# RG-LRU gate products packed as 64-row matmuls, with weight rounding moved to GpSimd and the layer-start work reordered

A Trainium2 kernel in Tile, reviewed for correctness before it was run.

## The reference

~~~python
import functools
import jax, jax.numpy as jnp
from jax import lax
import numpy as np
D_MODEL = 1024
BATCH = 1
SEQ = 128
DEPTH = 2
DEC_BATCH = 1
DEC_SEQ = 256
PAST_LEN = 128
GRID_W = 64
N_HEADS = 8
HEAD_DIM = 64
ATTN_W = N_HEADS * HEAD_DIM
NA_KH = 8
NA_KW = 16
POOL_WINDOWS = (2, 4, 8, 16)
N_POOL = 4
POOL_GRP = 128
POOL_W = N_POOL * POOL_GRP
LRU_W = 512
LRU_BLOCKS = 8
LRU_BLK = LRU_W // LRU_BLOCKS
LRU_C = 8.0
CONV_W = 4
N_BRANCH = 3
FF_HIDDEN = -(-8 * D_MODEL // (3 * 256)) * 256
SPLITS = (POOL_W, POOL_W + ATTN_W, POOL_W + 2 * ATTN_W, POOL_W + 3 * ATTN_W,
          POOL_W + 3 * ATTN_W + LRU_W, POOL_W + 3 * ATTN_W + 2 * LRU_W)
IN_W = POOL_W + 3 * ATTN_W + 2 * LRU_W + N_BRANCH * D_MODEL
Q_BLOCK = 128
EPS = 1e-6
NEG_INF = -1e30
ATTN_SCALE = HEAD_DIM ** -0.5
kernel_name = "hybrid_flow_pool_na_rglru_step"
def rmsnorm(x, g):
    xf = x.astype(jnp.float32)
    y = xf * lax.rsqrt(jnp.mean(xf * xf, axis=-1, keepdims=True) + EPS)
    return (y * g.astype(jnp.float32)).astype(x.dtype)
def pool_branch(up, pool_w, pool_scale):
    b, l, _ = up.shape
    xg = up.astype(jnp.float32).reshape(b, l, N_POOL, POOL_GRP)
    s = jnp.concatenate([jnp.zeros((b, 1, N_POOL, POOL_GRP), jnp.float32),
                         jnp.cumsum(xg, axis=1)], axis=1)
    t = jnp.arange(l)[:, None]
    half = jnp.array(POOL_WINDOWS, jnp.int32)[None, :] // 2
    lo = jnp.clip(t - half, 0, l)
    hi = jnp.clip(t + half, 0, l)
    g = jnp.arange(N_POOL)[None, :]
    cnt = (hi - lo).astype(jnp.float32)[None, :, :, None]
    d = (s[:, hi, g] - s[:, lo, g]) / cnt - xg
    y = jnp.einsum('blgc,gcd->blgd', d, pool_w.astype(jnp.float32)).reshape(b, l, POOL_W)
    return (y * pool_scale.astype(jnp.float32)).astype(up.dtype)
def context_attention(q, k, v):
    b, l, h, d = q.shape
    nb = l // Q_BLOCK
    qb = q.reshape(b, nb, Q_BLOCK, h, d).transpose(1, 0, 2, 3, 4)
    def one_block(qi):
        s = jnp.einsum('bqhd,bkhd->bhqk', qi, k).astype(jnp.float32) * ATTN_SCALE
        p = jax.nn.softmax(s, axis=-1).astype(v.dtype)
        return jnp.einsum('bhqk,bkhd->bqhd', p, v)
    o = lax.map(one_block, qb)
    return o.transpose(1, 0, 2, 3, 4).reshape(b, l, h, d)
def neighborhood_attention(q, k, v, ck, cv, rpb):
    b, l, h, d = q.shape
    rows = l // GRID_W
    w = GRID_W
    kh = min(NA_KH, rows)
    qg = q.reshape(b, rows, w, h, d)
    kg = k.reshape(b, rows, w, h, d)
    vg = v.reshape(b, rows, w, h, d)
    r = jnp.arange(rows)
    row0 = jnp.clip(r - kh // 2, 0, rows - kh)
    ridx = row0[:, None] + jnp.arange(kh)[None, :]
    kb = kg[:, ridx].reshape(b, rows, kh * w, h, d)
    vb = vg[:, ridx].reshape(b, rows, kh * w, h, d)
    cidx = jnp.arange(w)
    col0 = jnp.clip(cidx - NA_KW // 2, 0, w - NA_KW)
    col_ok = (cidx[None, :] >= col0[:, None]) & (cidx[None, :] < col0[:, None] + NA_KW)
    mask = jnp.broadcast_to(col_ok[:, None, :], (w, kh, w)).reshape(w, kh * w)
    dr = ridx - r[:, None] + (NA_KH - 1)
    dc = jnp.clip(cidx[None, :] - cidx[:, None], -(NA_KW - 1), NA_KW - 1) + (NA_KW - 1)
    bias = rpb[:, dr[:, None, :, None], dc[None, :, None, :]]
    bias = bias.reshape(h, rows, w, kh * w).astype(jnp.float32)
    s_lat = jnp.einsum('brqhd,brkhd->bhrqk', qg, kb).astype(jnp.float32) * ATTN_SCALE + bias
    s_lat = jnp.where(mask, s_lat, NEG_INF)
    s_ctx = jnp.einsum('brqhd,bkhd->bhrqk', qg, ck).astype(jnp.float32) * ATTN_SCALE
    p = jax.nn.softmax(jnp.concatenate([s_lat, s_ctx], axis=-1), axis=-1).astype(v.dtype)
    p_lat, p_ctx = p[..., :kh * w], p[..., kh * w:]
    o = (jnp.einsum('bhrqk,brkhd->brqhd', p_lat, vb)
         + jnp.einsum('bhrqk,bkhd->brqhd', p_ctx, cv))
    return o.reshape(b, l, h, d)
def linear_scan(a, bx, h0, reverse):
    def comb(left, right):
        return (left[0] * right[0], right[0] * left[1] + right[1])
    a_cum, b_cum = lax.associative_scan(comb, (a, bx), axis=1, reverse=reverse)
    return a_cum * h0[:, None, :] + b_cum
def rglru_branch(ux, conv_w, conv_b, wa, ba, wx, bx, lam, h0f, h0b):
    b, l, _ = ux.shape
    lpad = CONV_W // 2
    xp = jnp.pad(ux, ((0, 0), (lpad, CONV_W - 1 - lpad), (0, 0)))
    xc = conv_b
    for j in range(CONV_W):
        xc = xc + conv_w[j] * xp[:, j:j + l]
    xf = xc.astype(jnp.float32)
    xb = xf.reshape(b, l, LRU_BLOCKS, LRU_BLK)
    rg = jax.nn.sigmoid(jnp.einsum('blnc,encd->eblnd', xb, wa.astype(jnp.float32)).reshape(2, b, l, LRU_W)
                        + ba.astype(jnp.float32)[:, None, None, :])
    ig = jax.nn.sigmoid(jnp.einsum('blnc,encd->eblnd', xb, wx.astype(jnp.float32)).reshape(2, b, l, LRU_W)
                        + bx.astype(jnp.float32)[:, None, None, :])
    log_a = LRU_C * rg * jax.nn.log_sigmoid(lam.astype(jnp.float32))[:, None, None, :]
    a = jnp.exp(log_a)
    inp = jnp.sqrt(-jnp.expm1(2.0 * log_a)) * ig * xf[None]
    hf = linear_scan(a[0], inp[0], h0f, False)
    hb = linear_scan(a[1], inp[1], h0b, True)
    return hf, hb
def block(x, mod, attn_fn, h0f, h0b, g1, g2, w_in, pool_w, pool_scale, conv_w, conv_b,
          wa, ba, wx, bx, lam, w_branch, w_out, w_ff_in, w_ff_out):
    b, l, _ = x.shape
    sh1, sc1, gt1, sh2, sc2, gt2 = jnp.split(mod, 6, axis=-1)
    h = rmsnorm(x, g1) * (1 + sc1) + sh1
    u = h @ w_in
    u_pool, u_q, u_k, u_v, u_x, u_y, u_g = jnp.split(u, SPLITS, axis=-1)
    q = u_q.reshape(b, l, N_HEADS, HEAD_DIM)
    k = u_k.reshape(b, l, N_HEADS, HEAD_DIM)
    v = u_v.reshape(b, l, N_HEADS, HEAD_DIM)
    y_a = pool_branch(u_pool, pool_w, pool_scale)
    y_b = attn_fn(q, k, v).reshape(b, l, ATTN_W)
    hf, hb = rglru_branch(u_x, conv_w, conv_b, wa, ba, wx, bx, lam, h0f, h0b)
    y_c = ((hf + hb) * jax.nn.gelu(u_y.astype(jnp.float32))).astype(x.dtype)
    br = jnp.stack([y_a, y_b.astype(x.dtype), y_c], axis=2)
    proj = jnp.einsum('blnw,nwd->blnd', br, w_branch)
    gates = jax.nn.sigmoid(u_g.astype(jnp.float32)).reshape(b, l, N_BRANCH, D_MODEL)
    merged = jnp.sum(gates * proj.astype(jnp.float32), axis=2).astype(x.dtype)
    x = x + gt1 * (merged @ w_out)
    h2 = rmsnorm(x, g2) * (1 + sc2) + sh2
    fg, fu = jnp.split(h2 @ w_ff_in, 2, axis=-1)
    x = x + gt2 * ((jax.nn.silu(fg) * fu) @ w_ff_out)
    return x, k, v, hf, hb
def setup_inputs(seed: int = 0) -> dict:
    key = jax.random.key(seed)
    ks = jax.random.split(key, 32)
    f32 = jnp.float32
    nrm = lambda k, shape, s: jax.random.normal(k, shape, f32) * s
    u = jax.random.uniform(ks[21], (DEPTH, 2, LRU_W), f32, minval=0.9, maxval=0.999)
    p = u ** (1.0 / LRU_C)
    lam = jnp.log(p) - jnp.log1p(-p)
    return {
        "x_prompt": nrm(ks[0], (BATCH, SEQ, D_MODEL), 1.0),
        "x_sample": nrm(ks[1], (DEC_BATCH, DEC_SEQ, D_MODEL), 1.0),
        "cache_k": nrm(ks[2], (DEC_BATCH, DEPTH, PAST_LEN, N_HEADS, HEAD_DIM), 1.0),
        "cache_v": nrm(ks[3], (DEC_BATCH, DEPTH, PAST_LEN, N_HEADS, HEAD_DIM), 1.0),
        "state_lru": nrm(ks[4], (DEC_BATCH, DEPTH, 2, LRU_W), 0.5),
        "c": nrm(ks[5], (DEC_BATCH, D_MODEL), 1.0),
        "c_ctx": nrm(ks[6], (D_MODEL,), 1.0),
        "w_mod": nrm(ks[7], (DEPTH, D_MODEL, 6 * D_MODEL), 0.5 * D_MODEL ** -0.5),
        "b_mod": nrm(ks[8], (DEPTH, 6 * D_MODEL), 0.01),
        "g_norm1": 1.0 + nrm(ks[9], (DEPTH, D_MODEL), 0.05),
        "g_norm2": 1.0 + nrm(ks[10], (DEPTH, D_MODEL), 0.05),
        "w_in": nrm(ks[11], (DEPTH, D_MODEL, IN_W), D_MODEL ** -0.5),
        "pool_w": nrm(ks[12], (DEPTH, N_POOL, POOL_GRP, POOL_GRP), POOL_GRP ** -0.5),
        "pool_scale": 1.0 + nrm(ks[13], (DEPTH, POOL_W), 0.05),
        "na_rpb": nrm(ks[14], (DEPTH, N_HEADS, 2 * NA_KH - 1, 2 * NA_KW - 1), 0.1),
        "lru_conv_w": nrm(ks[15], (DEPTH, CONV_W, LRU_W), CONV_W ** -0.5),
        "lru_conv_b": nrm(ks[16], (DEPTH, LRU_W), 0.01),
        "lru_wa": nrm(ks[17], (DEPTH, 2, LRU_BLOCKS, LRU_BLK, LRU_BLK), LRU_BLK ** -0.5),
        "lru_ba": nrm(ks[18], (DEPTH, 2, LRU_W), 0.01),
        "lru_wx": nrm(ks[19], (DEPTH, 2, LRU_BLOCKS, LRU_BLK, LRU_BLK), LRU_BLK ** -0.5),
        "lru_bx": nrm(ks[20], (DEPTH, 2, LRU_W), 0.01),
        "lru_lambda": lam,
        "w_branch": nrm(ks[22], (DEPTH, N_BRANCH, ATTN_W, D_MODEL), ATTN_W ** -0.5),
        "w_out": nrm(ks[23], (DEPTH, D_MODEL, D_MODEL), D_MODEL ** -0.5),
        "w_ff_in": nrm(ks[24], (DEPTH, D_MODEL, 2 * FF_HIDDEN), D_MODEL ** -0.5),
        "w_ff_out": nrm(ks[25], (DEPTH, FF_HIDDEN, D_MODEL), FF_HIDDEN ** -0.5),
        "g_final": 1.0 + nrm(ks[26], (D_MODEL,), 0.05),
    }
def reference(x_prompt, x_sample, cache_k, cache_v, state_lru, c, c_ctx, w_mod, b_mod,
              g_norm1, g_norm2, w_in, pool_w, pool_scale, na_rpb, lru_conv_w, lru_conv_b,
              lru_wa, lru_ba, lru_wx, lru_bx, lru_lambda, w_branch, w_out, w_ff_in, w_ff_out,
              g_final):
    lws = [(g_norm1[l], g_norm2[l], w_in[l], pool_w[l], pool_scale[l], lru_conv_w[l], lru_conv_b[l],
            lru_wa[l], lru_ba[l], lru_wx[l], lru_bx[l], lru_lambda[l], w_branch[l], w_out[l],
            w_ff_in[l], w_ff_out[l]) for l in range(DEPTH)]
    xc = x_prompt
    n_ctx = x_prompt.shape[0]
    h0 = jnp.zeros((n_ctx, LRU_W), jnp.float32)
    ks_out, vs_out, hs_out = [], [], []
    for l in range(DEPTH):
        mod_ctx = jax.nn.silu(c_ctx) @ w_mod[l] + b_mod[l]
        xc, k, v, hf, hb = block(xc, mod_ctx, context_attention, h0, h0, *lws[l])
        ks_out.append(k)
        vs_out.append(v)
        hs_out.append(jnp.stack([hf[:, -1], hb[:, 0]], axis=1).astype(x_prompt.dtype))
    xs = x_sample
    for l in range(DEPTH):
        mod_lat = (jax.nn.silu(c) @ w_mod[l] + b_mod[l])[:, None, :]
        attn = functools.partial(neighborhood_attention, ck=cache_k[:, l], cv=cache_v[:, l], rpb=na_rpb[l])
        xs, _, _, _, _ = block(xs, mod_lat, attn,
                               state_lru[:, l, 0].astype(jnp.float32),
                               state_lru[:, l, 1].astype(jnp.float32), *lws[l])
    y_prompt = rmsnorm(xc, g_final)
    y_sample = rmsnorm(xs, g_final)
    new_cache_k = jnp.stack(ks_out, axis=1)
    new_cache_v = jnp.stack(vs_out, axis=1)
    new_state_lru = jnp.stack(hs_out, axis=1)
    return (y_prompt, y_sample, new_cache_k, new_cache_v, new_state_lru)
_drawn_inputs = setup_inputs
def setup_inputs(seed=0):
    import zlib
    import numpy as np
    out = dict(_drawn_inputs(seed))
    spreads = {}
    factors = {'cache_k': 8.832,
     'g_norm2': 2.788,
     'pool_scale': 5.259,
     'na_rpb': 64.0,
     'lru_ba': 38.669,
     'lru_bx': 8.0,
     'cache_v': 3.764}
    for name, (base, spread) in spreads.items():
        noise = np.random.default_rng([zlib.crc32(name.encode()), seed]).standard_normal(out[name].shape)
        drawn = base * np.exp(spread * noise) if base else spread * noise
        out[name] = __import__('jax').numpy.asarray(drawn.astype(out[name].dtype))
    for name, factor in factors.items():
        out[name] = (out[name] * factor).astype(out[name].dtype)
    return out
~~~

## The kernel before

This version passed the check below.

Parts that the change does not touch are left out, as marked.

~~~python
from contextlib import ExitStack
import numpy as np
import concourse.bass as bass
import concourse.tile as tile
from concourse import mybir
from concourse.masks import make_identity
F32 = mybir.dt.float32
F32R = mybir.dt.float32r
BF16 = mybir.dt.bfloat16
AF = mybir.ActivationFunctionType
OP = mybir.AluOpType
AX = mybir.AxisListType
L = 2
D = 1024
KD = D // 128
NC_, NL = 128, 256
NT = NC_ + NL
LW = NT + 2
FF = 2816
KF = FF // 128
SEG = ((0, 128), (128, 256))
SEGP = ((0, 128), (130, 256))
EPS = 1e-6
NEG = -1e30
PAR = {}
_o = 0
for _n, _w in (("g1", 8), ("g2", 8), ("bm", 48), ("ps", 4), ("cw", 16), ("cb", 4),
               ("ba2", 16), ("lam", 8), ("st", 8)):
    PAR[_n] = (_o, _w)
    _o += _w
PARW = _o
NPAR = L * PARW + 24
FIRST0 = (0, 1, 2, 3, 16, 17)
HW_ = 448
NU_S = NT + 2
PX = (16, 152)
WN = (8, 1, 1, 3)
MR = ((0.7, 2.3, 1.8, 0.3, 1.3, 1.1, 0.1), (0.6, 0.8, 0.8, 0.3, 1.3, 0.7, 0))
def chunk_order():
    o = []
    for l in range(L):
        ms = [0, 1, 2, 3, 16, 17, 18, 19, 20, 21, 22, 23]
        if l == 0:
            ms = [m for m in ms if m not in FIRST0]
        o += [("in", l, m, 8) for m in ms]
        o += [("pw", l, 0, 4)]
        for b in (0, 2, 1):
            o += [("in", l, 24 + b * 8, 8)]
            for d in range(8):
                if b == 0 and d in (2, 6):
                    o += [("lru", l, d // 4, 8)]
                if d < 7:
                    o += [("in", l, 25 + b * 8 + d, 8)]
                o += [("br", l, b * 8 + d, 4)]
            if b == 0:
                o += [("vw", l, j, 8) for j in range(4)]
                for p in range(4):
                    o += [("in", l, 4 + p, 8), ("in", l, 8 + p, 8)]
        o += [("wo", l, d, 8) for d in range(8)]
        for i in range(KF):
            o += [("fi", l, 2 * i, 8), ("fi", l, 2 * i + 1, 8)]
        for d in range(8):
            o += [("fo", l, 3 * d, 8), ("fo", l, 3 * d + 1, 8), ("fo", l, 3 * d + 2, 6)]
    return o
def build(nc, A):
    outs = {
        "y": nc.dram_tensor("out_y", (3, 128, D), F32, kind="ExternalOutput").ap(),
        "k": nc.dram_tensor("out_k", (L, 4, 128, 128), F32, kind="ExternalOutput").ap(),
        "v": nc.dram_tensor("out_v", (L, 4, 128, 128), F32, kind="ExternalOutput").ap(),
        "s": nc.dram_tensor("out_s", (L, 128, 8), F32, kind="ExternalOutput").ap(),
    }
    with tile.TileContext(nc) as tc, ExitStack() as ctx:
        emit(ctx, tc, A, outs)
def emit(ctx, tc, A, outs):
    nc = tc.nc
    V, S, G, T, Q = nc.vector, nc.scalar, nc.gpsimd, nc.tensor, nc.sync
    cp = ctx.enter_context(tc.tile_pool(name="cp", bufs=1))
    wp = ctx.enter_context(tc.tile_pool(name="wp", bufs=4))
    hp = ctx.enter_context(tc.tile_pool(name="hp", bufs=60))
    sp = ctx.enter_context(tc.tile_pool(name="sp", bufs=12))
    pp = ctx.enter_context(tc.tile_pool(name="pp", bufs=8, space=bass.MemoryType.PSUM))
    ctx.enter_context(tc.manual_schedule())
    def heap(name, dt=F32):
        return hp.tile([128, HW_], dt, name=name, tag="t", align_bytes=256)
    def psum(name="ps"):
        return pp.tile([128, 512], F32, name=name, tag="ps")
    def small(name, w=8):
        return sp.tile([128, w], F32, name=name, tag="s")
    par = cp.tile([128, NPAR], F32, name="par")
    Q.dma_start(out=par, in_=A["par"])
    xt = [cp.tile([128, NT], F32, name=f"x{d}") for d in range(KD)]
# ... lines 92 to 101 left out
    cth = cp.tile([128, 16], F32, name="cth")
    S.activation(cth, cfm, AF.Tanh, scale=0.5)
    V.scalar_tensor_tensor(cth, cth, 1.0, cfm, op0=OP.add, op1=OP.mult)
    V.tensor_scalar(sAh[0][:, :, 0:2], cth.rearrange("p (k s) -> p k s", s=2), 0.5, None, op0=OP.mult)
    ident = cp.tile([128, 128], F32, name="ident")
    make_identity(nc, ident)
    onec = cp.tile([128, 1], F32, name="onec")
    V.memset(onec, 1.0 / D)
    mhalf = cp.tile([128, 3], F32, name="mhalf")
    V.memset(mhalf, -0.5)
    sel = cp.tile([128, 2], F32, name="sel")
    V.tensor_reduce(sel, ident.rearrange("p (g r) -> p r g", r=32)[:, 0:2], axis=AX.X, op=OP.add)
    edge = cp.tile([128, 4, 2, 8], F32, name="edge")
    cmask = cp.tile([128, 64], F32, name="cmask")
    def build_consts():
        ti = small("ti")
        G.iota(ti, pattern=[[1, 8]], base=0, channel_multiplier=0, allow_small_or_imprecise_dtypes=True)
        for g in range(4):
            h = float(1 << g)
            V.tensor_scalar(edge[:, g, 0], ti, h, None, op0=OP.add)
            V.tensor_scalar(edge[:, g, 1], ti, -1.0, 2 * h - 1, op0=OP.mult, op1=OP.add)
            yield
        V.tensor_scalar(edge[:, :, 1], edge[:, :, 1], 1.0, None, op0=OP.max)
# ... lines 125 to 137 left out
    dpall = cp.tile([128, L, 8 * 4], F32, name="dpall")
# ... lines 139 to 171 left out
    modv = [cp.tile([128, 6, 8, 2], F32, name=f"modv{l}") for l in range(L)]
# ... lines 173 to 179 left out
    crow = cp.tile([128, 2, D], F32, name="crow")
    def load_crow():
        Q.dma_start(out=crow, in_=A["crow"].unsqueeze(0).to_broadcast([128, 2, D]))
    def silu_crow():
        for s in range(2):
            t = wp.tile([128, D], F32, name="crt", tag="wm", bufs=2, align_bytes=512)
            S.activation(t, crow[:, s], AF.Tanh, scale=0.5)
            V.scalar_tensor_tensor(crow[:, s], t, 1.0, crow[:, s], op0=OP.add, op1=OP.mult)
    mod_order = []
    for l in range(L):
        for comp in (1, 0, 2, 4, 3, 5):
            if l > 0 or comp > 1:
                mod_order += [(l, comp, d) for d in range(8)]
    mst = {"dma": 0, "run": 0, "t": {}}
    def mod_dma(n):
        while mst["dma"] < min(n, len(mod_order)):
            l, comp, d = mod_order[mst["dma"]]
            t = wp.tile([128, D], F32, name="wm", tag="wm", bufs=2, align_bytes=512)
# ... lines 198 to 200 left out
    def mod_step():
# ... lines 202 to 210 left out
        j = wp.tile([128, D], BF16, name="junk", tag="junk", bufs=1, align_bytes=512)
# ... lines 212 to 221 left out
    def mod_until(l, comp):
        want = 2 * mod_order.index((l, comp, 7)) + 2
        while mst["run"] < want:
            mod_step()
    order = chunk_order()
    NH = 6
    NR = 6
    ws = {"dma": 0, "cv": 0, "lo": 0, "use": 0, "raw": {}, "w": {}}
    def w_dma(n):
        while ws["dma"] < min(n, len(order)):
            kind, l, m, nk = order[ws["dma"]]
            t = wp.tile([128, 8, 128], F32, name="raw", tag="raw", bufs=NR, align_bytes=512)
            if kind == "fo":
                src = A["fo"][l, m // 3][:, (m % 3) * 8:(m % 3) * 8 + nk]
            else:
                src = A[kind][l, m]
            Q.dma_start(out=t[:, :nk], in_=src)
            ws["raw"][ws["dma"]] = t
            ws["dma"] += 1
    def w_hi(n):
        while ws["cv"] < min(n, len(order)):
            i = ws["cv"]
            if i - ws["lo"] > 1:
                w_lo1()
            w_dma(i + 1)
            nk = order[i][3]
            r = ws["raw"].pop(i)
            hi = wp.tile([128, 8, 128], F32R, name="whi", tag="whi", bufs=NH, align_bytes=512)
            S.activation(hi[:, :nk], r[:, :nk], AF.Copy)
            ws["w"][i] = (r, hi)
            ws["cv"] += 1
    def w_lo1():
        i = ws["lo"]
        nk = order[i][3]
        r, hi = ws["w"][i]
        lo = wp.tile([128, 8, 128], F32R, name="wlo", tag="wlo", bufs=NH, align_bytes=512)
        V.tensor_tensor(lo[:, :nk], r[:, :nk], hi[:, :nk].bitcast(F32), op=OP.subtract)
        ws["w"][i] = (hi, lo)
        ws["lo"] += 1
    def w_lo(n):
        n = min(n, len(order))
        while ws["lo"] < n:
            w_hi(ws["lo"] + 1)
            w_lo1()
    def w_get(kind, l, m):
        i = ws["use"]
        assert order[i][:3] == (kind, l, m), (order[i], kind, l, m)
        ws["use"] += 1
        w_lo(i + 1)
        return ws["w"].pop(i)
    def w_ahead(done, full=False):
        n = ws["use"] + NH - done
        w_lo(min(ws["cv"], n))
        w_hi(n)
        if full or done > 2:
            w_lo(n if full or done > 3 else n - 1)
        w_dma(min(n + NR, ws["lo"] + NR))
    def mm3(ps, w, k, mv, start, stop, n=NT):
        hi, lo = w
        T.matmul(ps[:, :n], hi[:, k], mv[0][:, :n], start=start, stop=False)
        T.matmul(ps[:, :n], lo[:, k], mv[0][:, :n], start=False, stop=False)
        T.matmul(ps[:, :n], hi[:, k], mv[1][:, :n], start=False, stop=stop)
    def split_from(src, n=NT, scale=1.0, name="s"):
        hi, lo = heap(name + "h", F32R), heap(name + "l", F32R)
        S.activation(hi[:, :n], src, AF.Copy, scale=scale)
        if isinstance(scale, float) and scale == 1.0:
            V.tensor_tensor(lo[:, :n], src, hi[:, :n].bitcast(F32), op=OP.subtract)
        else:
            V.scalar_tensor_tensor(lo[:, :n], src, scale, hi[:, :n].bitcast(F32), op0=OP.mult, op1=OP.subtract)
        return hi, lo
    def split_g(put, src, n=NT, scale=1.0, name="s"):
        hi, lo = heap(name + "h", F32R), heap(name + "l", F32R)
        S.activation(hi[:, :n], src, AF.Copy, scale=scale)
        yield
        if isinstance(scale, float) and scale == 1.0:
            V.tensor_tensor(lo[:, :n], src, hi[:, :n].bitcast(F32), op=OP.subtract)
        else:
            V.scalar_tensor_tensor(lo[:, :n], src, scale, hi[:, :n].bitcast(F32), op0=OP.mult, op1=OP.subtract)
        put((hi, lo))
    def putter(dct, key):
# ... lines 302 to 305 left out
    side = []
    lazy = []
    def tick():
        for g in list(evq):
            if next(g, "end") == "end":
                evq.remove(g)
        if lazy:
            push(lazy.pop(0))
    def flush():
        while evq or lazy:
            tick()
    def push(e):
        if next(e, "end") != "end":
            evq.append(e)
    def side_step(n=1):
        for _ in range(n):
# ... lines 322 to 326 left out
    def after(units=1.0):
        macc[0] += modr[0] * units
        while macc[0] >= 1:
            mod_step()
            macc[0] -= 1
    def job(mems, mv, evac, units=1.0, full=False):
        wl = [[w_get(*key[:3]) + (key[3],) for key in mem] for mem in mems]
        w_ahead(sum(len(m) for m in mems), full)
        pss = [psum() for _ in mems]
        nk = sum(c[2] for c in wl[0])
        if len(mems) > 1:
            for k in range(nk):
# ... lines 339 to 353 left out
    xs = {}
    def prep_x(l, which, d, shift=True):
        sc, sh = (1, 0) if which == 1 else (4, 3)
        hi, lo = heap("xsh", F32R), heap("xsl", F32R)
# ... lines 358 to 367 left out
        xs[d] = (hi, lo)
    def sq_add(d, add=True):
        sq = heap("sq")
        S.activation(sq[:, :NT], xt[d], AF.Square)
# ... lines 372 to 399 left out
    def stats2(rs):
        R = psum("R")
# ... lines 402 to 404 left out
        return R
    def normed(l, which, R, mv):
        sc, sh = (1, 0) if which == 1 else (4, 3)
        hs = {}
# ... lines 409 to 412 left out
        def affine(d):
            if d < KD:
                h = hs[d]
                if d % 2 == 0:
                    V.tensor_scalar(h[:, 0:128], h[:, 0:128], modv[l][:, sc, d, 0:1], modv[l][:, sh, d, 0:1],
                                    op0=OP.mult, op1=OP.add)
                for s, (o, n) in enumerate(SEG):
                    if s or d % 2:
                        S.activation(h[:, o:o + n], h[:, o:o + n], AF.Identity,
                                     scale=modv[l][:, sc, d, s:s + 1], bias=modv[l][:, sh, d, s:s + 1])
        for d in range(3):
            mult(d)
        for d in range(2):
            affine(d)
        for d in range(KD):
            mult(d + 3)
            affine(d + 2)
            mv.append(split_from(hs.pop(d)[:, :NT], name="h"))
            yield
    def undo(ps, Rs):
        sm = small("shw")
        V.tensor_copy(sm[:, 0:2], ps[:, NT:NT + 2])
        t = heap("un")
        V.tensor_tensor(t[:, :NT], ps[:, :NT], Rs[:, :NT], op=OP.mult)
        return t, sm
    def first_group(l, which, keys, evs, kst):
        wl = [w_get(*key[:3]) for key in keys]
        w_ahead(len(keys))
        pss = [psum() for _ in keys]
        rs = R = None
        mv = []
        for k in range(KD):
            for g in range(len(keys)):
                mm3(pss[g], wl[g], k, xs[k], k == 0, k == KD - 1, n=NU_S)
            if k == kst:
                rs = stats1()
            if k == kst + 1:
                R = stats2(rs)
        xs.clear()
        Rs = heap("Rs")
        S.activation(Rs[:, :NT], R[:, :NT], AF.Copy)
        for i, _ in enumerate(normed(l, which, R, mv)):
            pass
        w_ahead(0)
        for ps, ev in zip(pss, evs):
            lazy.append(ev(undo(ps, Rs)))
        return mv
    def seg_copy(dst, offs, src):
        for s, ((o, n), b) in enumerate(zip(SEG, offs)):
            if isinstance(src, tuple):
                S.activation(dst[:, b:b + n], src[0][:, o:o + n], AF.Identity, bias=src[1][:, s:s + 1])
            else:
                S.activation(dst[:, b:b + n], src[:, o:o + n], AF.Copy)
    def branch_pool(l, g, up, y):
        h = 1 << g
# ... lines 468 to 481 left out
        yield from split_g(putter(y, ("pd", g)), dt[:, :NT], name="pd")
    def pool_proj(l, y):
        w = w_get("pw", l, 0)
        w_ahead(1)
        def ev(g, ps):
            yield from split_g(putter(y, (0, g)), ps[:, :NT], scale=P("ps", l, g), name="ya")
        for g in range(4):
            ps = psum()
            mm3(ps, w, g, y.pop(("pd", g)), True, True)
            push(ev(g, ps))
    def branch_conv(l, c, xp, y):
        t = heap("cv")
        S.activation(t[:, :LW], xp[:, 0:LW], AF.Identity, scale=P("cw", l, c), bias=P("cb", l, c))
        yield
        for j in range(1, 4):
            V.scalar_tensor_tensor(t[:, :LW], xp[:, j:j + LW], P("cw", l, j * 4 + c), t[:, :LW],
                                   op0=OP.mult, op1=OP.add)
        yield
        yield from split_g(lambda v: y.update({("xc", c): (t, v)}), t[:, :LW], n=LW, name="xc")
    def lru_gates(l, c, w, y):
        q = dpar[l]
        xc, mv = y.pop(("xc", c))
        for e in range(2):
            pa, px = psum(), psum()
            mm3(pa, w, (c % 2) * 4 + e * 2, mv, True, True, n=LW)
            mm3(px, w, (c % 2) * 4 + e * 2 + 1, mv, True, True, n=LW)
            def ev(pa, px, i, e):
                n = slice(0, LW)
                th, ti, t2 = heap("th"), heap("ti"), heap("t2")
                S.activation(th[:, n], pa[:, n], AF.Tanh, scale=0.5, bias=q[:, i:i + 1])
                S.activation(ti[:, n], px[:, n], AF.Tanh, scale=0.5, bias=q[:, 8 + i:9 + i])
                C, C2 = q[:, 16 + i:17 + i], q[:, 24 + i:25 + i]
                S.activation(t2[:, n], th[:, n], AF.Tanh, scale=C2, bias=C2)
                S.activation(th[:, n], th[:, n], AF.Exp, scale=C, bias=C)
                yield
                V.scalar_tensor_tensor(ti[:, n], ti[:, n], 1.0, xc[:, n], op0=OP.add, op1=OP.mult)
                V.scalar_tensor_tensor(t2[:, n], th[:, n], 1.0, t2[:, n], op0=OP.add, op1=OP.mult)
                V.scalar_tensor_tensor(th[:, n], t2[:, n], 2.0, t2[:, n], op0=OP.subtract, op1=OP.mult)
                yield
                S.activation(t2[:, n], t2[:, n], AF.Identity, scale=-1.0, bias=1.0)
                y["lru", c, e] = (t2, th, ti)
            push(ev(pa, px, e * 4 + c, e))
    def branch_lru_scan(l, y):
        for c in range(4):
            for e in range(2):
                a, nb, gi = y["lru", c, e]
                S.activation(nb[:, :LW], nb[:, :LW], AF.Sqrt, scale=-0.25)
        yield
        st = cp.tile([128, 4, 2], F32, name=f"st{l}")
        pend = []
        def pend_step():
            for g in list(pend):
                if next(g, "end") == "end":
                    pend.remove(g)
        for c in range(4):
            hs = []
            for e in range(2):
                a, nb, gi = y.pop(("lru", c, e))
                V.tensor_tensor(gi[:, :LW], gi[:, :LW], nb[:, :LW], op=OP.mult)
                hf = heap("hf")
                for s, ((o, n), (po, _)) in enumerate(zip(SEG, SEGP)):
                    init = 0.0 if s == 0 else P("st", l, e * 4 + c)
                    A_, B_, O_ = a[:, po:po + n], gi[:, po:po + n], hf[:, o:o + n]
                    if e == 1:
                        A_, B_, O_ = A_[:, ::-1], B_[:, ::-1], O_[:, ::-1]
                    V.tensor_tensor_scan(O_, A_, B_, init, op0=OP.mult, op1=OP.add)
                G.tensor_copy(st[:, c, e:e + 1], hf[:, 127:128] if e == 0 else hf[:, 0:1])
                hs.append(hf)
                pend_step()
                yield
            yc = hs[0]
            V.tensor_tensor(yc[:, :NT], yc[:, :NT], hs[1][:, :NT], op=OP.add)
            V.tensor_tensor(yc[:, :NT], yc[:, :NT], y.pop(("gy", c))[:, :NT], op=OP.mult)
            pend.append(split_g(putter(y, (2, c)), yc[:, :NT], name="yc"))
            pend_step()
        while pend:
            yield
            pend_step()
        G.dma_start(out=outs["s"][l], in_=st.rearrange("p c e -> p (c e)"))
    def load_attn(l, y, p):
        for h in (2 * p, 2 * p + 1):
            t = heap("bias")
            rpb = A["rpb"]
            for rr in range(2):
# ... lines 566 to 568 left out
                G.dma_start(out=t[rr * 64:(rr + 1) * 64, :384].rearrange("p (r c) -> p r c", r=6), in_=src)
            y["bias", h] = t
        t = heap("ckv")
        G.dma_start(out=t[:, :256].rearrange("p (a c) -> p a c", a=2), in_=A["ckv"][l, p])
        y["ckv", p] = t
    def mask_bias(y, p):
        for h in (2 * p, 2 * p + 1):
            t = y["bias", h][:, :384].rearrange("p (r c) -> p r c", r=6)
            V.tensor_tensor(t, t, cmask.unsqueeze(1).to_broadcast([128, 6, 64]), op=OP.add)
    def branch_attn(l, y):
        def scores(p, qt):
            ss = [psum("sc") for _ in range(2)]
            q, k, ck = y["q", p], y["k", p], y["ckv", p]
            parts = [(slice(0, 256), k, slice(128, 384), 128 + qt * 128), (slice(256, 384), ck, slice(0, 128), 128 + qt * 128)]
            if qt == 0:
                parts.append((slice(384, 512), k, slice(0, 128), 0))
            for o_, m, c_, qo in parts:
                for hh in range(2):
                    r = slice(64 * hh, 64 * hh + 64)
                    T.matmul(ss[hh][:, o_], q[r, qo:qo + 128], m[r, c_], start=True, stop=True)
            return ss
        def soft_a(s, h, qt):
# ... lines 591 to 593 left out
            prs = [pr, m]
            S.activation(pr[:, 256:384], s[:, 256:384], AF.Copy)
            if qt == 0:
                pc = heap("pc")
                S.activation(pc[:, :128], s[:, 384:512], AF.Copy)
                prs.append(pc)
            V.tensor_reduce(m[:, 0:n], s[:, 256:256 + n * 128].rearrange("p (a c) -> p a c", a=n),
                            axis=AX.X, op=OP.max)
            r4 = dict(r=4)
            V.tensor_tensor_reduce(pr[:, 0:256].rearrange("p (r c) -> p r c", **r4),
                                   s[:, 0:256].rearrange("p (r c) -> p r c", **r4),
                                   y["bias", h][:, bo:bo + 256].rearrange("p (r c) -> p r c", **r4)[:, :, ::-1],
                                   op0=OP.add, op1=OP.max, scale=1.0, scalar=m[:, 0:1], accum_out=m[:, 0:1])
            V.tensor_scalar(m[:, 2:2 + n], m[:, 0:n], -1.0, None, op0=OP.mult)
            return prs
# ... lines 609 to 659 left out
        while i < nu + 7 or pend:
# ... lines 661 to 691 left out
            yield
    def ev_pool(l, g, y):
        def f(ps):
            t = heap("up")
# ... lines 696 to 700 left out
        return f
    def ev_ux(l, c, y):
        def f(ps):
            t = heap("xp")
# ... lines 705 to 727 left out
    def ev_values(l, y, pss):
        vv = [heap("vv") for _ in range(4)]
        for t in range(3):
# ... lines 731 to 736 left out
            if t < 2:
                yield
    def ev_gate(th):
        def f(ps):
            t = heap("tg")
# ... lines 742 to 745 left out
        return f
    def ev_branch(th, bi, d, mg, mo):
        def f(ps):
            t = th.pop(0)
# ... lines 750 to 797 left out
    def start(y):
        wmt, wk = {}, {}
        def load_mod(comp, dp, tag):
            for kh in range(2):
                t = wp.tile([128, 4, 256], F32, name="w0", tag=tag, bufs={"raw": NR, "wm": 2}.get(tag, NH), align_bytes=512)
# ... lines 803 to 820 left out
        def first_mod():
# ... lines 822 to 854 left out
            yield
        def mod_sel(comp, dp, sb):
            ps = psum("mt")
            for j in range(2):
# ... lines 859 to 872 left out
        for j2 in range(2):
            t = wmt[j2] = wp.tile([128, 8, 128], F32, name="w0", tag="raw", bufs=NR, align_bytes=512)
# ... lines 875 to 924 left out
        rs = Rs = None
        ts, un = [], []
        for k in range(KD):
            if k + 1 < KD:
# ... lines 929 to 932 left out
            if k == 6:
                rs = stats1()
            prod(k, 0, range(1 if k == 0 else 0, 3))
            if k == 0:
                next(fm)
                next(fm)
            if k in (1, 2, 4):
                dp = (k + 2) // 2
                mod_sel(1, dp, sb)
                preps(dp)
            if k == 6:
                R = stats2(rs)
                Rs = heap("Rs")
                S.activation(Rs[:, :NT], R[:, :NT], AF.Copy)
                for d in range(KD):
                    t = heap("h")
                    for s, (o, n) in enumerate(SEG):
                        V.scalar_tensor_tensor(t[:, o:o + n], xt[d][:, o:o + n], modv[0][:, 1, d, s:s + 1],
                                               Rs[:, o:o + n], op0=OP.mult, op1=OP.mult)
                    ts.append(t)
            if k == 7:
                raw7 = ws["raw"][0]
                w_lo(1)
                sb = mod_acc(0, 1)
                mod_sel(0, 0, sb0)
            prod(k, 1)
            if k in (0, 1, 3):
                sb = mod_acc(1, (k + 3) // 2)
            if k == 6:
                sb0 = mod_acc(0, 0)
        w7 = w_get("in", 0, 18)
        sb0 = mod_acc(0, 2)
        for ps in pss:
            t = heap("un")
            V.tensor_tensor(t[:, :NT], ps[:, :NT], Rs[:, :NT], op=OP.mult)
            un.append(t)
        p7 = psum()
        for k in range(KD):
            mm3(p7, w7, k, xs[k], k == 0, k == KD - 1)
            if k == 3:
                mod_sel(0, 1, sb)
                sb = mod_acc(0, 3)
                w_lo(2)
                mod_sel(0, 2, sb0)
            if k == 5:
                mod_sel(0, 3, sb)
        xs.clear()
        sb = sb0 = None
        mv = []
        sh0 = modv[0][:, 0]
        V.tensor_copy(sAh[0][:, :, 0:2], sh0)
        for d in range(KD):
            hi, lo = heap("hh", F32R), heap("hl", F32R)
            for s, (o, n) in enumerate(SEG):
                S.activation(hi[:, o:o + n], ts[d][:, o:o + n], AF.Identity, bias=sh0[:, d, s:s + 1])
            for s, (o, n) in enumerate(SEG):
                V.scalar_tensor_tensor(lo[:, o:o + n], ts[d][:, o:o + n], sh0[:, d, s:s + 1],
                                       hi[:, o:o + n].bitcast(F32), op0=OP.add, op1=OP.subtract)
            mv.append((hi, lo))
        ts = None
        t = heap("un")
        V.tensor_tensor(t[:, :NT], p7[:, :NT], Rs[:, :NT], op=OP.mult)
        un.append(t)
        fb = [psum("fb") for _ in range(3)]
        for k0 in (0, 4):
            for hf in range(3):
                for j in range(4):
                    k = k0 + j
                    n = 384 if hf < 2 else 128
                    T.matmul(fb[hf][32 * j:32 * j + 32, 0:n], sAh[0][:, k],
                             wk.pop((k, hf))[:, :n] if hf < 2 else raw7[:, k],
                             start=k < 4, stop=k >= 4, skip_group_check=True)
        raw7 = None
        sAh.clear()
        sb = [heap("mb") for _ in range(3)]
        for hf in range(3):
            n = 384 if hf < 2 else 128
            S.activation(sb[hf][:, :n], fb[hf][:, :n], AF.Copy)
        ps = psum("mt")
        for g in range(7):
            T.matmul(ps[:, 2 * g:2 * g + 2], sb[g // 3][:, (g % 3) * 128:(g % 3) * 128 + 128], sel,
                     start=True, stop=True)
        shw = cp.tile([128, 14], F32, name="shw0")
        V.tensor_copy(shw, ps[:, 0:14])
        evs = [ev_pool(0, g, y) for g in range(4)] + [ev_ux(0, c, y) for c in range(3)]
        for g, ev in enumerate(evs):
            lazy.append(ev((un[g], shw[:, 2 * g:2 * g + 2])))
        load_crow()
        w_ahead(0)
        return mv
    for l in range(L):
        y = {}
        if l == 0:
            mv = start(y)
            todo = [19, 20, 21, 22, 23]
        else:
            mv = first_group(l, 1, [("in", l, m) for m in range(4)], [ev_pool(l, g, y) for g in range(4)], 2)
            modr[0] = MR[l][6]
            todo = [16, 17, 18, 19, 20, 21, 22, 23]
        def win(m, ev, **kw):
            job([[("in", l, m, 8)]], mv, ev, **kw)
        for m in todo:
            win(m, ev_pool(l, m, y) if m < 4 else ev_ux(l, m - 16, y) if m < 20 else ev_uy(l, m - 20, y))
        def qkv(p):
            if p < 3:
                load_attn(l, y, p + 1)
            win(4 + p, ev_qkv(l, "q", p, y))
            win(8 + p, ev_qkv(l, "k", p, y))
        def values_job():
            pss = [psum("vt") for _ in range(3)]
            for j in range(4):
                hi, lo = [t.rearrange("p (a b) m -> p a (b m)", a=2) for t in w_get("vw", l, j)]
                w_ahead(1)
                for kk in range(2):
                    k = 2 * j + kk
                    for t in range(3):
                        xh, xl = [m[:, 128 * t:128 * t + 128] for m in mv[k]]
                        T.matmul(pss[t], xh, hi[:, kk], start=k == 0, stop=False)
                        T.matmul(pss[t], xl, hi[:, kk], start=False, stop=False)
                        T.matmul(pss[t], xh, lo[:, kk], start=False, stop=k == KD - 1)
                tick()
                side_step()
                after()
            push(ev_values(l, y, pss))
        while lazy:
            tick()
        tick()
        pool_proj(l, y)
        mg, mo, th = {}, {}, []
        lw = None
        for bi, b in enumerate((0, 2, 1)):
            if b == 2:
                while (2, 3) not in y:
                    side_step()
            modr[0] = MR[l][bi]
            if b == 1:
                while side:
                    side_step()
                    tick()
            win(24 + b * 8, ev_gate(th), units=0.67)
            for d in range(8):
                if b == 0 and d in (2, 6):
                    lw = w_get("lru", l, d // 4)
                if b == 0 and d in (2, 4, 6):
                    lru_gates(l, d // 2 - 1, lw, y)
                if d < 7:
                    win(25 + b * 8 + d, ev_gate(th), units=0.67)
                job([[("br", l, b * 8 + d, 4)]], [y[b, c] for c in range(4)], ev_branch(th, bi, d, mg, mo), units=0.33)
            if b == 0:
                lru_gates(l, 3, lw, y)
                lw = None
                for c in range(4):
                    y.pop((0, c))
                flush()
                side.append(branch_lru_scan(l, y))
                side.append(branch_attn(l, y))
                modr[0] = MR[l][3]
                load_attn(l, y, 0)
                values_job()
                for p in range(4):
                    qkv(p)
        flush()
        mv = None
        y.clear()
        mod_until(l, 3)
        modr[0] = 0
        mov = [mo[d] for d in range(8)]
        for d in range(8):
            job([[("wo", l, d, 8)]], mov, ev_res(l, 2, d, (l, 2)), full=d == 7)
# ... lines 1102 to 1123 left out
        sv = svl = None
    yb = [psum("yt") for _ in range(6)]
    def out_t(d, js=range(3)):
        for j in js:
            o = (d % 4) * 128
            T.transpose(yb[2 * j + d // 4][:, o:o + 128], xg[d][:, j * 128:(j + 1) * 128], ident)
    def first_ts():
        for d in range(3):
            out_t(d)
    rs = stats1(first_ts)
    out_t(3)
    for j in range(3):
        for d in range(4, KD):
            out_t(d, (j,))
    for i, (j, hf) in enumerate(((0, 0), (1, 0), (2, 0), (0, 1), (1, 1), (2, 1))):
        t = wp.tile([128, 512], F32, name="yo", tag="whi", bufs=NH, align_bytes=512)
        if i % 2:
            V.tensor_scalar(t, yb[2 * j + hf], rs[:, j:j + 1], None, op0=OP.mult)
        else:
            S.activation(t, yb[2 * j + hf], AF.Copy, scale=rs[:, j:j + 1])
        (S if i == 4 else Q).dma_start(out=outs["y"][j, :, hf * 512:hf * 512 + 512], in_=t)
def layout(i):
    c = np.ascontiguousarray
    f = {k: np.asarray(v) for k, v in i.items()}
    A = {}
    x = np.concatenate([f["x_prompt"][0], f["x_sample"][0]], axis=0)
    A["x"] = c(x.T.reshape(8, 128, NT))
    par = []
    def fm(a):
        a = np.asarray(a).reshape(-1, 128)
        return a.T
    for l in range(L):
        par += [fm(f["g_norm1"][l]), fm(f["g_norm2"][l]), fm(f["b_mod"][l]), fm(f["pool_scale"][l]),
                fm(f["lru_conv_w"][l]), fm(f["lru_conv_b"][l]), fm(f["lru_ba"][l]), fm(f["lru_bx"][l]),
                fm(f["lru_lambda"][l]), fm(f["state_lru"][0, l])]
    par.append(fm(f["g_final"]))
    par.append(np.stack([f["c_ctx"], f["c"][0]]).reshape(2, 8, 128).transpose(2, 1, 0).reshape(128, 16))
    A["par"] = c(np.concatenate(par, axis=1))
    A["crow"] = c(np.stack([f["c_ctx"], f["c"][0]]))
    A["wm"] = c(f["w_mod"].transpose(0, 2, 1).reshape(L, 6, 8, 128, D))
    def tiles(w):
        Lx, K, M = w.shape
        return c(w.reshape(Lx, K // 128, 128, M // 128, 128).transpose(0, 3, 2, 1, 4))
    A["in"] = tiles(f["w_in"])
    wm0 = f["w_mod"][0, :, :2 * D].reshape(8, 128, 2, 4, 256)
    A["wm0"] = c(wm0.transpose(2, 3, 1, 0, 4))
    A["wm00"] = c(A["wm0"][1, 0].reshape(128, 8, 2, 128).transpose(2, 0, 1, 3))
    w0 = A["in"][0][list(FIRST0)].reshape(2, 3, 128, 8, 128)
    A["in0"] = c(w0.transpose(3, 0, 2, 1, 4).reshape(8, 2, 128, 384))
    wv = f["w_in"][:, :, 1536:2048].reshape(L, 4, 2, 128, 512)
    A["vw"] = c(wv.transpose(0, 1, 3, 2, 4).reshape(L, 4, 128, 8, 128))
    A["pw"] = c(f["pool_w"].transpose(0, 2, 1, 3).reshape(L, 1, 128, 4, 128))
    lru = np.zeros((L, 4, 2, 2, 128, 128), np.float32)
    for w, name in enumerate(("lru_wa", "lru_wx")):
        a = f[name]
        for ch in range(4):
            for half in range(2):
                r = slice(64 * half, 64 * half + 64)
                lru[:, ch, :, w, r, r] = a[:, :, 2 * ch + half]
    A["lru"] = c(lru.reshape(L, 2, 8, 128, 128).transpose(0, 1, 3, 2, 4))
    br = f["w_branch"].reshape(L, 3, 4, 128, 8, 128).transpose(0, 1, 4, 3, 2, 5)
    A["br"] = c(br.reshape(L, 24, 128, 4, 128))
    A["wo"] = tiles(f["w_out"])
    fi = f["w_ff_in"].reshape(L, 8, 128, 2, KF, 128).transpose(0, 4, 3, 2, 1, 5)
    A["fi"] = c(fi.reshape(L, 2 * KF, 128, 8, 128))
    A["fo"] = tiles(f["w_ff_out"])
    A["rpb"] = c(f["na_rpb"][..., ::-1].reshape(-1))
    ck = f["cache_k"][0].reshape(L, 128, 4, 128).transpose(0, 2, 3, 1)
    cv = f["cache_v"][0].reshape(L, 128, 4, 128).transpose(0, 2, 1, 3)
    A["ckv"] = c(np.stack([ck, cv], axis=3))
    return A
def kernel(**inputs):
    import concourse.bacc as _bacc
    from concourse.bass_utils import run_bass_kernel_spmd as _run
    arrays = layout(inputs)
    nc = _bacc.Bacc("TRN2", target_bir_lowering=False, num_devices=1, dynamic_dma_scratch_size=8192)
    aps, feed = {}, {}
    for n, a in arrays.items():
        feed[f"in_{n}"] = a
        aps[n] = nc.dram_tensor(f"in_{n}", a.shape, mybir.dt.from_np(a.dtype), kind="ExternalInput").ap()
    build(nc, aps)
    r = _run(nc, [feed], core_ids=[0])
    R = r.results[0]
    y = np.asarray(R["out_y"]).reshape(NT, D)
    k = np.asarray(R["out_k"]).reshape(L, 512, 128).transpose(0, 2, 1).reshape(1, L, 128, 8, 64)
    v = np.asarray(R["out_v"]).reshape(L, 4, 128, 128).transpose(0, 2, 1, 3).reshape(1, L, 128, 8, 64)
    s = np.asarray(R["out_s"]).reshape(L, 128, 4, 2).transpose(0, 3, 2, 1).reshape(1, L, 2, 512)
    c = np.ascontiguousarray
    return c(y[None, :128]), c(y[None, 128:]), c(k), c(v), c(s)
~~~

## The change

The gate weights stop being zero-padded block diagonals. Each 64-row half now carries its `wa` and `wx` blocks side by side, so two row-tiled matmul streams into separate banks replace two full products, and the `lru` chunk halves. Some load leaves ScalarE: GpSimd rounds the `vw` and first-branch `br` weights and forms the final `1 - t2` of the gates. The layer-0 shift projection (`rest`), the pool projection and the gates are re-timed so that PE has other work while their inputs are prepared.

~~~diff
--- before.py
+++ after.py
@@ -42,14 +42,15 @@
         ms = [0, 1, 2, 3, 16, 17, 18, 19, 20, 21, 22, 23]
         if l == 0:
             ms = [m for m in ms if m not in FIRST0]
         o += [("in", l, m, 8) for m in ms]
-        o += [("pw", l, 0, 4)]
         for b in (0, 2, 1):
             o += [("in", l, 24 + b * 8, 8)]
+            if b == 0:
+                o += [("pw", l, 0, 4)]
             for d in range(8):
-                if b == 0 and d in (2, 6):
-                    o += [("lru", l, d // 4, 8)]
+                if b == 0 and d in (0, 4):
+                    o += [("lru", l, d // 4, 4)]
                 if d < 7:
                     o += [("in", l, 25 + b * 8 + d, 8)]
                 o += [("br", l, b * 8 + d, 4)]
             if b == 0:
@@ -246,9 +247,12 @@
             w_dma(i + 1)
             nk = order[i][3]
             r = ws["raw"].pop(i)
             hi = wp.tile([128, 8, 128], F32R, name="whi", tag="whi", bufs=NH, align_bytes=512)
-            S.activation(hi[:, :nk], r[:, :nk], AF.Copy)
+            if order[i][0] == "vw" or order[i][0] == "br" and order[i][2] < 8:
+                G.tensor_copy(hi[:, :nk], r[:, :nk])
+            else:
+                S.activation(hi[:, :nk], r[:, :nk], AF.Copy)
             ws["w"][i] = (r, hi)
             ws["cv"] += 1
     def w_lo1():
         i = ws["lo"]
@@ -501,27 +505,33 @@
     def lru_gates(l, c, w, y):
         q = dpar[l]
         xc, mv = y.pop(("xc", c))
         for e in range(2):
-            pa, px = psum(), psum()
-            mm3(pa, w, (c % 2) * 4 + e * 2, mv, True, True, n=LW)
-            mm3(px, w, (c % 2) * 4 + e * 2 + 1, mv, True, True, n=LW)
-            def ev(pa, px, i, e):
+            pb = [psum(), psum()]
+            j = (c % 2) * 2 + e
+            for wi, mi in ((0, 0), (1, 0), (0, 1)):
+                for b in range(2):
+                    r = slice(64 * b, 64 * b + 64)
+                    T.matmul(pb[b][:, :LW], w[wi][r, j], mv[mi][r, :LW], start=wi + mi == 0, stop=mi == 1)
+            def ev(pb, i, e):
                 n = slice(0, LW)
                 th, ti, t2 = heap("th"), heap("ti"), heap("t2")
-                S.activation(th[:, n], pa[:, n], AF.Tanh, scale=0.5, bias=q[:, i:i + 1])
-                S.activation(ti[:, n], px[:, n], AF.Tanh, scale=0.5, bias=q[:, 8 + i:9 + i])
+                for t, o, f in ((th, 0, 0), (ti, 8, 1)):
+                    for b in range(2):
+                        r, rs = slice(64 * b, 64 * b + 64), slice(64 * (b ^ f), 64 * (b ^ f) + 64)
+                        S.activation(t[r, n], pb[b][rs, n], AF.Tanh, scale=0.5, bias=q[r, o + i:o + i + 1])
                 C, C2 = q[:, 16 + i:17 + i], q[:, 24 + i:25 + i]
                 S.activation(t2[:, n], th[:, n], AF.Tanh, scale=C2, bias=C2)
                 S.activation(th[:, n], th[:, n], AF.Exp, scale=C, bias=C)
+                yield
                 yield
                 V.scalar_tensor_tensor(ti[:, n], ti[:, n], 1.0, xc[:, n], op0=OP.add, op1=OP.mult)
                 V.scalar_tensor_tensor(t2[:, n], th[:, n], 1.0, t2[:, n], op0=OP.add, op1=OP.mult)
                 V.scalar_tensor_tensor(th[:, n], t2[:, n], 2.0, t2[:, n], op0=OP.subtract, op1=OP.mult)
                 yield
-                S.activation(t2[:, n], t2[:, n], AF.Identity, scale=-1.0, bias=1.0)
+                G.tensor_scalar(t2[:, n], t2[:, n], -1.0, 1.0, op0=OP.mult, op1=OP.add)
                 y["lru", c, e] = (t2, th, ti)
-            push(ev(pa, px, e * 4 + c, e))
+            push(ev(pb, e * 4 + c, e))
     def branch_lru_scan(l, y):
         for c in range(4):
             for e in range(2):
                 a, nb, gi = y["lru", c, e]
@@ -1007,32 +1017,35 @@
         sb = [heap("mb") for _ in range(3)]
         for hf in range(3):
             n = 384 if hf < 2 else 128
             S.activation(sb[hf][:, :n], fb[hf][:, :n], AF.Copy)
-        ps = psum("mt")
-        for g in range(7):
-            T.matmul(ps[:, 2 * g:2 * g + 2], sb[g // 3][:, (g % 3) * 128:(g % 3) * 128 + 128], sel,
-                     start=True, stop=True)
-        shw = cp.tile([128, 14], F32, name="shw0")
-        V.tensor_copy(shw, ps[:, 0:14])
-        evs = [ev_pool(0, g, y) for g in range(4)] + [ev_ux(0, c, y) for c in range(3)]
-        for g, ev in enumerate(evs):
-            lazy.append(ev((un[g], shw[:, 2 * g:2 * g + 2])))
+        def rest():
+            ps = psum("mt")
+            for g in range(7):
+                T.matmul(ps[:, 2 * g:2 * g + 2], sb[g // 3][:, (g % 3) * 128:(g % 3) * 128 + 128], sel,
+                         start=True, stop=True)
+            shw = cp.tile([128, 14], F32, name="shw0")
+            V.tensor_copy(shw, ps[:, 0:14])
+            evs = [ev_pool(0, g, y) for g in range(4)] + [ev_ux(0, c, y) for c in range(3)]
+            for g, ev in enumerate(evs):
+                lazy.append(ev((un[g], shw[:, 2 * g:2 * g + 2])))
         load_crow()
         w_ahead(0)
-        return mv
+        return mv, rest
     for l in range(L):
         y = {}
         if l == 0:
-            mv = start(y)
+            mv, rest = start(y)
             todo = [19, 20, 21, 22, 23]
         else:
             mv = first_group(l, 1, [("in", l, m) for m in range(4)], [ev_pool(l, g, y) for g in range(4)], 2)
             modr[0] = MR[l][6]
             todo = [16, 17, 18, 19, 20, 21, 22, 23]
         def win(m, ev, **kw):
             job([[("in", l, m, 8)]], mv, ev, **kw)
         for m in todo:
+            if m == 20 and l == 0:
+                rest()
             win(m, ev_pool(l, m, y) if m < 4 else ev_ux(l, m - 16, y) if m < 20 else ev_uy(l, m - 20, y))
         def qkv(p):
             if p < 3:
                 load_attn(l, y, p + 1)
@@ -1053,12 +1066,8 @@
                 tick()
                 side_step()
                 after()
             push(ev_values(l, y, pss))
-        while lazy:
-            tick()
-        tick()
-        pool_proj(l, y)
         mg, mo, th = {}, {}, []
         lw = None
         for bi, b in enumerate((0, 2, 1)):
             if b == 2:
@@ -1069,19 +1078,24 @@
                 while side:
                     side_step()
                     tick()
             win(24 + b * 8, ev_gate(th), units=0.67)
+            if b == 0:
+                while lazy:
+                    tick()
+                tick()
+                pool_proj(l, y)
             for d in range(8):
-                if b == 0 and d in (2, 6):
-                    lw = w_get("lru", l, d // 4)
-                if b == 0 and d in (2, 4, 6):
-                    lru_gates(l, d // 2 - 1, lw, y)
+                if b == 0 and d % 2 == 0:
+                    if d % 4 == 0:
+                        lw = w_get("lru", l, d // 4)
+                    lru_gates(l, d // 2, lw, y)
+                    if d % 4 == 2:
+                        lw = None
                 if d < 7:
                     win(25 + b * 8 + d, ev_gate(th), units=0.67)
                 job([[("br", l, b * 8 + d, 4)]], [y[b, c] for c in range(4)], ev_branch(th, bi, d, mg, mo), units=0.33)
             if b == 0:
-                lru_gates(l, 3, lw, y)
-                lw = None
                 for c in range(4):
                     y.pop((0, c))
                 flush()
                 side.append(branch_lru_scan(l, y))
@@ -1172,16 +1186,16 @@
     A["in0"] = c(w0.transpose(3, 0, 2, 1, 4).reshape(8, 2, 128, 384))
     wv = f["w_in"][:, :, 1536:2048].reshape(L, 4, 2, 128, 512)
     A["vw"] = c(wv.transpose(0, 1, 3, 2, 4).reshape(L, 4, 128, 8, 128))
     A["pw"] = c(f["pool_w"].transpose(0, 2, 1, 3).reshape(L, 1, 128, 4, 128))
-    lru = np.zeros((L, 4, 2, 2, 128, 128), np.float32)
+    lru = np.zeros((L, 4, 2, 128, 128), np.float32)
     for w, name in enumerate(("lru_wa", "lru_wx")):
         a = f[name]
         for ch in range(4):
-            for half in range(2):
-                r = slice(64 * half, 64 * half + 64)
-                lru[:, ch, :, w, r, r] = a[:, :, 2 * ch + half]
-    A["lru"] = c(lru.reshape(L, 2, 8, 128, 128).transpose(0, 1, 3, 2, 4))
+            for b in range(2):
+                o = 64 * (b ^ w)
+                lru[:, ch, :, 64 * b:64 * b + 64, o:o + 64] = a[:, :, 2 * ch + b]
+    A["lru"] = c(lru.reshape(L, 2, 4, 128, 128).transpose(0, 1, 3, 2, 4))
     br = f["w_branch"].reshape(L, 3, 4, 128, 8, 128).transpose(0, 1, 4, 3, 2, 5)
     A["br"] = c(br.reshape(L, 24, 128, 4, 128))
     A["wo"] = tiles(f["w_out"])
     fi = f["w_ff_in"].reshape(L, 8, 128, 2, KF, 128).transpose(0, 4, 3, 2, 1, 5)
~~~

## The check

The check is the build for the chip, then a run in the instruction-level simulator with its race detector on. The run must end, and the outputs must be finite and agree with the reference within bounds. The ways it can end:

A. it passes
B. a data race: two accesses to the same memory (SBUF, PSUM or DRAM) that nothing orders, a PSUM bank conflict among them
C. a semaphore race: a wait that different increments can meet, or an increment or clear that is not ordered with a wait and can change what the wait sees
D. deadlock or hang: instructions wait on each other for ever, whether the build finds the cycle, the simulator stops, or the run times out
E. NaN or inf turns up in an output or on the way
F. wrong values: finite, but they differ from the reference by more than the check allows
G. a read of memory that was never written or still holds another tile's data, or an access out of bounds
H. the build refuses the kernel: no space, an operand or instruction that the hardware rules do not allow, or a check of the builder such as low-precision accumulation
I. the chip stops the program with an error

## The review, before the run

**Gate layout.** Host row block `b` puts `wa` at columns `64*b` and `wx` at `64*(b ^ 1)`, so all four 64x64 quadrants are filled. `reshape(L, 2, 4, 128, 128)` gives slot `(ch%2)*2+e`, which equals `j`. Chunk length 4 matches the DMA, `hi[:, :4]` and `j <= 3`. The evacuation reads `wa` from `rs = 64*b` and `wx` from `64*(b^1)`, and writes both to `r` with bias columns `i` and `8+i`. This is consistent.

**PSUM.** Each `pb[b]` is its own bank. The order is (hi,hi) start, (lo,hi), (hi,lo) stop, so there is one start per bank. All 128 partitions by 386 columns are written before the tanh reads. Different row tiles never share a bank, the case the Trainium skill's PSUM page warns about. `scores` already uses K=64 at partitions 0 and 64.

**Partition shift.** The `ti` tanh reads PSUM at 64 and writes SBUF at 0, or the reverse. Starts and counts are legal quadrants, and the bias lies on the output's partitions. Row-tiled F32R is new in the visible code. No rule shown forbids either.

**Chunk order.** Uses run in24, pw, lru0, in25, br0, ..., br3, lru1. `chunk_order` emits the same, so the assert in `w_get` holds.

**Weight slots (6).** At `win(25)` the live `whi` tiles are lru0, the current chunk and five ahead, which is seven. The last one, br2 on GpSimd, waits for `win(25)`'s matmuls. Those need in25 (already split) and a bank freed by tanh reads queued earlier, so there is no cycle. The old code had the same seven while `lw` was held. `w_lo` stops at chunks already rounded, so VectorE does not wait on the newest `hi`; `wlo` peaks at six.

**Banks (8).** `pool_proj` holds four until its `lo` ops, and `lru_gates(0)` takes four. The ninth, for `win(25)`, can take one released by the tanh ops, which are queued earlier on ScalarE.

**Heap (60).** Near d=6 and d=7: mv 16, pool pairs 8, gates and merged 8, LRU triples 24, gy 4. That totals 60, plus `xc3` briefly. A waiting gate tile is released by the STT ops of `br6`'s tick, and those depend only on earlier ScalarE work. Tight, but not circular.

**`rest` closure.** It keeps `un` and `sb` referenced for the whole kernel. Slot release cannot hinge on Python references: in `start`, `pss` (six), `p7` and `fb` (three) are all in scope against eight banks, and that version passed.

**GpSimd.** All new operands are SBUF. `G.tensor_copy` into F32R followed by `r - hi.bitcast(F32)` keeps hi+lo equal to the weight if the write rounds. `G.tensor_scalar` equals the old Identity with scale -1 and bias 1. Its tile is read only after `flush()`, which covers the extra `yield`.

**Least trusted place: generator readiness.** `lru_gates(0)` now pops `("xc", 0)` at d=0. In layer 0, `rest()` queues seven lazy items after `win(19)`. With one tick per job, `win(20)` through `win(24)` push p0 to p3 and u0, the drain pushes u1 and u2, and one tick follows. p3 gets five advances, as before. u0 gets four. `branch_conv` plus `split_g` needs exactly four if `ev_ux` adds no yield of its own; one more would raise a KeyError during the build. `ev_ux` is not shown, but its copy and the first convolution op are both on ScalarE, so no yield is needed between them. The later `xc` values have several more jobs. `y[0, c]` needs one tick, which `win(25)` should supply.

**Numerics.** The same three-product split is kept; only zero terms disappear.

Chances: A 66, B 3, C 1, D 8, E 2, F 6, G 3, H 10, I 1.

Forecast: A

## The result

The version passed the check. It also gave the right result on a Trainium2 chip.

## Which parts matter

Each of these was run through the same check:

- the change without its part at lines 46 to 250 (from `o += [("pw", l, 0, 4)]`) of the kernel before: was refused by the build ("AssertionError: in_.size() = 65536, out.size() = 131072 in_.shape = (128, 4, 128), out.shape = (128, 8, 128) /   line 1040, in win: job([[("in", l, m, 8)]], mv, ev, **kw) /   line 334, in job: w_ahead(sum(len(m) for m in mems), full)")

## Why

**Gate layout.** The pass rests first on four edits that agree. `layout` writes `wa` of half `b` at columns `64*b` and `wx` at `64*(b ^ 1)`. The kernel computes `pb[b]` from rows `64*b`, and `S.activation(t[r, n], pb[b][rs, n], ...)` reads `wa` straight and `wx` from the swapped half. Bias rows `q[r, ...]` stay with the output partitions. Dropping `^ f` in the evacuation would give finite but wrong input gates, because each half would read the other product.

**PSUM.** The two row tiles write `pb[0]` and `pb[1]`, which are separate banks. Each bank gets one start (`wi + mi == 0`) and one stop (`mi == 1`), over all 128 output partitions. The Trainium skill's PSUM page says that different row tiles writing one bank and quadrant collide, or silently give wrong sums. Sharing one `psum()` between the halves would be that slip.

**Chunk table.** `("lru", l, d // 4, 4)` sets both the DMA length and the rounding length. The run with lines 46 to 250 left unchanged decides this point. The prefetch `w_dma` still asked for eight slots of a four-slot array, and the build stopped with `in_.size() = 65536, out.size() = 131072`. That is 128\*4\*128 against 128\*8\*128. The failure came in read-ahead under `w_ahead`.

**Readiness, layer 0.** `rest()` puts seven items in `lazy` before `win(20)`. Take one tick per job. The five jobs 20 to 24 push four pool items and then u0. The drain pushes u1 and u2, and one `tick()` follows. u0 therefore advances four times: once when pushed, twice in the drain, once after. `branch_conv` with its `split_g` stores `("xc", 0)` on the fourth advance if `ev_ux` has no yield of its own. `lru_gates(l, 0, ...)` pops it right after `pool_proj`. By this count, removing the single `tick()` after the drain would end the build in a KeyError.

`y[0, c]` is as tight. `pool_proj` pushes each `split_g` to its first yield, and the tick in `win(25)` runs the subtraction and stores the pair. The first `br` job then reads it. With `pool_proj` moved after `win(24)`, one tick remains where there were two.

**Weight slots.** While `lw` is held, seven `whi` tiles are wanted from six slots at `win(25)`. The waiter is the `G.tensor_copy` for the last chunk, inside `w_ahead`, earlier in code. The holder is the matmul group of chunk 25, later in `job`. PE does not need the waiting copy. It needs chunk 25, already split, and a bank whose tanh reads were emitted earlier. The wait therefore ends.

**GpSimd.** Its new operands all lie in SBUF. `lo` is computed as `r - hi.bitcast(F32)`, so the pair still sums to the weight, up to what the F32R write of `lo` rounds off. `G.tensor_scalar(..., -1.0, 1.0, ...)` is the same `1 - t2`. The added `yield` is absorbed, because `flush()` runs before `branch_lru_scan` is queued.

**Not settled.** `ev_ux`, the body of `putter` and most of `job` are left out, so the tick counts rest partly on the pass itself. No run separates the GpSimd rounding, the `rest` deferral or the second `yield`: not run. Whether `rest` keeping `un` and `sb` alive costs heap slots is not measured.

## On a chip

The version also gave the right result on a Trainium2 chip, so nothing remains open about its values in that run. A simulator pass alone would leave open how the two row-tiled F32R streams and the partition-shifting ScalarE evacuation behave on silicon. The Trainium skill's PSUM page supports the separate banks, and the chip run stated in the result supports the rest.

## The review in hindsight

The forecast was right. The step that did most was the count under "generator readiness": "u0 gets four. `branch_conv` plus `split_g` needs exactly four if `ev_ux` adds no yield of its own". It turned a vague worry about moving the gates to d=0 into a number, and named the condition that the hidden lines had to meet. The pass agrees with it.

The check that "Chunk length 4 matches the DMA, `hi[:, :4]` and `j <= 3`" was confirmed in its DMA part: with the old table the build refused the `lru` DMA on exactly that mismatch.

One step was right but brief: the pool result was closed with "`y[0, c]` needs one tick, which `win(25)` should supply". That place has no more slack than u0 and deserved the same explicit count of push, tick and read.

The remark that GpSimd's copy is sound "if the write rounds" also stayed conditional. If the copy did not round, `lo` would be zero and the low-order correction from the weights would vanish. The pass only shows that the outputs stay within bounds.

## What to carry to other kernels

When a weight array is repacked, trace the new block length through the host layout, the chunk table, the DMA and the index in the matmul. Here the stale length in the old table made the build refuse the kernel; a stale matmul index was not run and need not be refused. When matmuls are split into row tiles, give each row tile its own PSUM bank and check that the evacuation reads each product from the half where the host put it. When a consumer of generator-built tiles moves earlier, count the advances each producer gets before the first pop.
